# A change to a kernel

A Trainium2 kernel in raw Bass. Each change is traced through the code before it is run; then its result is given, and at the end why.

## The inputs

From the reference program:

~~~python
D_MODEL = 1024
BATCH = 1
SEQ = 2048
DEPTH = 1
N_MIXERS = 2
N_SSM_LAYERS = (DEPTH + N_MIXERS - 1) // N_MIXERS
N_ATTN_LAYERS = DEPTH // N_MIXERS
SSM_EXPAND = 2
SSM_D_INNER = SSM_EXPAND * D_MODEL
SSM_HEAD_DIM = 64
SSM_HEADS = SSM_D_INNER // SSM_HEAD_DIM
SSM_STATE = 128
SSM_GROUPS = 8
SSM_HEADS_PER_GROUP = SSM_HEADS // SSM_GROUPS
SSM_CONV = 4
SSM_CHUNK = 256
SSM_CONV_DIM = SSM_D_INNER + 2 * SSM_GROUPS * SSM_STATE
SSM_IN_DIM = SSM_D_INNER + SSM_CONV_DIM + SSM_HEADS
ATTN_HEADS = 16
ATTN_HEAD_DIM = D_MODEL // ATTN_HEADS
MOBA_BLOCK = 256
MOBA_TOPK = 3
Q_BLOCK = 128
N_EXPERTS = 32
N_EXPERT_GROUPS = 4
EXPERTS_PER_GROUP = N_EXPERTS // N_EXPERT_GROUPS
TOP_K = 2
D_EXPERT = 512
DEEPNORM_ALPHA = (2.0 * DEPTH) ** 0.25
DEEPNORM_BETA = (8.0 * DEPTH) ** -0.25
LN_EPS = 1e-5
RMS_EPS = 1e-5
NEG_INF = -1e30
kernel_name = "hybrid_ssd_moba_grouped_moe_deepnorm"
~~~

The reference program's inputs, by name, type and shape:

~~~text
x: float32 [1, 2048, 1024]
c: float32 [1, 1024]
w_ada: float32 [1, 1024, 6144]
b_ada: float32 [1, 6144]
ln_g: float32 [1, 2, 1024]
ln_b: float32 [1, 2, 1024]
ssm_w_in: float32 [1, 1024, 6176]
ssm_conv_w: float32 [1, 4, 4096]
ssm_conv_b: float32 [1, 4096]
ssm_dt_bias: float32 [1, 32]
ssm_a_log: float32 [1, 32]
ssm_d: float32 [1, 32]
ssm_norm_w: float32 [1, 2048]
ssm_w_out: float32 [1, 2048, 1024]
attn_w_qkv: float32 [0, 1024, 3072]
attn_w_o: float32 [0, 1024, 1024]
w_router: float32 [1024, 32]
b_router: float32 [32]
moe_w_gate: float32 [1, 32, 1024, 512]
moe_w_up: float32 [1, 32, 1024, 512]
moe_w_down: float32 [1, 32, 512, 1024]
~~~

## The kernel

This version passes the check below. Parts that the changes do not touch are left out, as marked.

~~~python
from contextlib import ExitStack
import concourse.bass as bass
from concourse import mybir
F32 = mybir.dt.float32
F32R = mybir.dt.float32r
I32 = mybir.dt.int32
ALU = mybir.AluOpType
ACT = mybir.ActivationFunctionType
AX = mybir.AxisListType
P = 128
D = 1024
SEQ = 2048
KK = D // P
TT = SEQ // P
DI = 2048
GROUPS = 8
STATE = 128
HEADS = 32
RH = HEADS // GROUPS
HD = 64
GW = RH * HD
SPAN = 512
SPANS = SEQ // SPAN
SUBS = SPAN // P
# ... lines 25 to 29 left out
TAPS = 4
CONV = 4
PARTS = CONV + 1
EXPERTS = 32
# ... lines 34 to 36 left out
ALPHA = 2.0 ** 0.25
EPS = 1e-5
MAXT = 64
NTAB = MAXT + 2
EARLY = 13
YTILES = DI // P
def in_loop(i, low=0, high=1 << 30):
    return not isinstance(i, int) or low <= i < high
def constants(nc, k, ctx):
    block = ctx.enter_context(nc.Block())
    @block.gpsimd
    def _(pool):
        nc.gpsimd.memset(k.ident[:], 0.0).then_inc(k.const_set, 1)
        nc.gpsimd.memset(k.ones[:], 1.0).then_inc(k.const_set, 1)
        nc.gpsimd.memset(k.mask[:], 1.0).then_inc(k.const_set, 1)
        nc.gpsimd.memset(k.below[:], 1.0).then_inc(k.const_set, 1)
        nc.gpsimd.memset(k.last_row[:], 0.0).then_inc(k.const_set, 1)
        nc.gpsimd.memset(k.negh[:], -0.5).then_inc(k.const_set, 1)
        nc.gpsimd.iota(k.tidx_i[:], pattern=[[1, P]], base=0, channel_multiplier=0).then_inc(k.const_set, 1)
        nc.gpsimd.iota(k.tok_i[:], pattern=[[P, TT]], base=0, channel_multiplier=1).then_inc(k.const_set, 1)
        nc.gpsimd.memset(k.eps[:], EPS).then_inc(k.const_set, 1)
        pool.wait_ge(k.const_set, 9)
        nc.gpsimd.affine_select(out=k.ident[:], in_=k.ident[:], compare_op=ALU.not_equal, fill=1.0, base=0,
                                pattern=[[-1, P]], channel_multiplier=1).then_inc(k.const_set, 1)
        nc.gpsimd.affine_select(out=k.mask[:], in_=k.mask[:], compare_op=ALU.is_ge, fill=0.0, base=0,
                                pattern=[[1, P]], channel_multiplier=-1).then_inc(k.const_set, 1)
        nc.gpsimd.affine_select(out=k.last_row[:], in_=k.last_row[:], compare_op=ALU.not_equal, fill=1.0,
                                base=1 - P, pattern=[[0, P]], channel_multiplier=1).then_inc(k.const_set, 1)
        nc.gpsimd.affine_select(out=k.below[:], in_=k.below[:], compare_op=ALU.is_gt, fill=0.0, base=0,
                                pattern=[[1, P]], channel_multiplier=-1).then_inc(k.const_set, 1)
        nc.gpsimd.tensor_copy(k.tidx[:], k.tidx_i[:]).then_inc(k.const_set, 1)
        nc.gpsimd.tensor_copy(k.tok[:], k.tok_i[:]).then_inc(k.const_set, 1)
        pool.wait_ge(k.const_set, 15)
def clear_semaphores(nc, k):
    with nc.Block() as block:
        @block.gpsimd
        def _(pool):
            for s in k.used:
                pool.sem_clear(s)
def stage(nc, k, build, *args):
    with ExitStack() as semaphores:
        k.used, k.semaphores = [], semaphores
        build(nc, k, *args)
        clear_semaphores(nc, k)
def modulated_input(nc, k):
    with ExitStack() as ctx:
        sb, ps, sem = k.makers(ctx)
# ... lines 84 to 94 left out
        bcol = sb("bcol", [P, 16], F32)
# ... lines 96 to 112 left out
        ada_rows = (acP, rowP)
        trP = [ps(f"trP{s}", [P, 512]) for s in range(4)]
        small_in, c_act, cs_ready = sem("small_in"), sem("c_act"), sem("cs_ready")
# ... lines 116 to 120 left out
        hm_out, dt_mm, chain, act_chain, ac_mm = (
            [sem(f"hm_out{b}") for b in range(2)], *(sem(n) for n in ("dt_mm", "chain", "act_chain", "ac_mm")))
        ac_tr, row_ready, row_out, x_used = sem("ac_tr"), sem("row_ready"), sem("row_out"), sem("x_used")
        end_mm = sem("end_mm")
        par_done = sem("par_done")
        block = ctx.enter_context(nc.Block())
        w_ada = k.d["w_ada"].rearrange("(kk p) n -> p kk n", p=P)
# ... lines 128 to 134 stand in the diff
            sp.dma_start(k.drow[:], k.d["d_skip"].partition_broadcast(P)).then_inc(small_in, 16)
            sp.dma_start(k.nwcol[:], k.d["norm_w"]).then_inc(small_in, 16)
            sp.dma_start(wdt[:], k.d["w_in"].rearrange("(kk p) n -> p kk n", p=P)[:, :, COL_DT:COL_DT + HEADS]
                         ).then_inc(small_in, 16)
            for s in range(NS):
                sp.dma_start(wa[s], w_ada[:, :, s * 512:(s + 1) * 512]).then_inc(wa_in[s], 16)
            for tb in range(TB):
                if tb + 2 < TB:
                    sp.wait_ge(x_used, tb + 1)
                    for j in range(4):
                        i = 4 * (tb % 2) + j
                        sp.dma_start(xt[i][:], k.d["x"][(8 + i) * P:(9 + i) * P, :]).then_inc(x_in[i], 16)
                sp.wait_ge(lo_ready, KK * (tb + 1))
                sp.dma_start(k.hmd[tb], hl[tb % 2][:].rearrange("p s k t -> p (s k t)").bitcast(F32)
                             ).then_inc(hm_out[tb % 2], 16)
            for b in range(2):
                sp.wait_ge(hm_out[b], 16 * TB // 2)
            sp.wait_ge(row_ready, 1)
            sp.dma_start(k.acd.rearrange("(q h) t -> h q t", h=P), acrow[:]).then_inc(row_out, 16)
            sp.wait_ge(row_out, 16)
        @block.scalar
        def _(act):
            act.wait_ge(small_in, 16 * 8)
            nc.scalar.activation(c_th[:], c_in[:], ACT.Tanh, scale=0.5).then_inc(c_act, 1)
# ... lines 159 to 161 left out
            for s in range(NS):
                act.wait_ge(ada_mm, s + 1)
                nc.scalar.copy(arow[:, s * 512:(s + 1) * 512], ada_rows[s % 2][0:1, :]).then_inc(arow_done, 1)
            for tb in range(TB):
                for kk in range(KK):
# ... lines 167 to 169 left out
                    nc.scalar.copy(hl[tb % 2][:, 0, kk, :], hf[tb % 2][:, kk, :]).then_inc(hi_ready, 1)
# ... lines 171 to 173 left out
                nc.scalar.copy(dts[:], dtP[0:HEADS, :]).then_inc(dts_done, 1)
            act.wait_ge(chain, 5)
            nc.scalar.activation(e[:], nv[:], ACT.Exp).then_inc(act_chain, 1)
            nc.scalar.activation(al[:], al[:], ACT.Exp).then_inc(act_chain, 1)
            act.wait_ge(chain, 6)
            nc.scalar.activation(ln[:], u[:], ACT.Ln).then_inc(act_chain, 1)
            act.wait_ge(chain, 15)
            nc.scalar.activation(k.tab[:, 2, :], k.tab[:, 1, :], ACT.Exp).then_inc(act_chain, 1)
            act.wait_ge(ac_tr, 1)
            nc.scalar.copy(acrow[:].rearrange("p q t -> p (q t)"), rowP[:]).then_inc(row_ready, 1)
            act.wait_ge(end_mm, 1)
            nc.scalar.activation(k.tab[:, 4, :], acP[:], ACT.Exp).then_inc(act_chain, 1)
            act.wait_ge(chain, 16)
            nc.scalar.activation(k.tab[:, 3, :], k.tab[:, 3, :], ACT.Exp).then_inc(act_chain, 1)
        @block.tensor
        def _(pe):
            pe.wait_ge(cs_ready, 1)
            for s in range(NS):
# ... lines 192 to 194 left out
                for kk in range(KK):
                    mm = nc.tensor.matmul(ada_rows[s % 2][0:1, :], k.cs[:, kk:kk + 1], wa[s][:, kk, :],
                                          start=kk == 0, stop=kk == KK - 1)
                mm.then_inc(ada_mm, 1)
# ... lines 199 to 202 left out
            def dt_product(tb, kk):
# ... lines 204 to 206 left out
                mm = nc.tensor.matmul(dtP[0:HEADS, :], wdt[:, kk, :], hf[tb % 2][:, kk, :],
                                      start=kk == 0, stop=kk == KK - 1)
                if kk == KK - 1:
                    mm.then_inc(dt_mm, 1)
# ... lines 211 to 231 left out
            pe.wait_ge(chain, 14)
            nc.tensor.matmul(acP[:], k.mask[:], dta[:], start=True, stop=True).then_inc(ac_mm, 1)
            pe.wait_ge(chain, 15)
# ... lines 235 to 239 left out
        def _(dve):
            count = [0]
            def link(ins):
                count[0] += 1
                ins.then_inc(chain, 1)
                dve.wait_ge(chain, count[0])
            dve.wait_ge(small_in, 16 * 8)
            nc.vector.tensor_scalar(k.par[:], k.par[:], 0.5, None, ALU.mult).then_inc(par_done, 1)
            nc.vector.tensor_scalar(k.nwcol[:], k.nwcol[:], 0.5, None, ALU.mult).then_inc(par_done, 1)
# ... lines 249 to 255 left out
            def low_part(tb, kk):
                dve.wait_ge(hi_ready, KK * tb + kk + 1)
                nc.vector.tensor_tensor(hl[tb % 2][:, 1, kk, :], hf[tb % 2][:, kk, :],
                                        hl[tb % 2][:, 0, kk, :].bitcast(F32), ALU.subtract).then_inc(lo_ready, 1)
# ... lines 260 to 307 left out
def mixer_steps(nc, k):
    with ExitStack() as ctx:
        sb, ps, sem = k.makers(ctx)
        PIECES = CONV + 2
# ... lines 312 to 319 left out
        w_hi = [w[:] for w in wc_hi] + [wz_hi[:, :, h * P:(h + 1) * P] for h in range(2)]
        w_lo = [w[:] for w in wc_lo] + [wz_lo[:, :, h * P:(h + 1) * P] for h in range(2)]
# ... lines 322 to 351 left out
        block = ctx.enter_context(nc.Block())
# ... lines 353 to 357 left out
        def cols(j, a=0, n=SUBS):
# ... lines 359 to 362 left out
        def _(sp):
# ... lines 364 to 374 left out
            def rows(i):
# ... lines 376 to 434 left out
        def _(pool):
            def products(j, h):
                part = cols(j, 2 * h, 2)
# ... lines 438 to 462 left out
            def root(j, h):
                part = slice(2 * h, 2 * h + 2)
# ... lines 465 to 476 left out
        def _(pe):
            def unit(i, m, half):
# ... lines 479 to 487 left out
                for q in range(12 * half, 12 * half + 12):
                    wp, hp, kk = order[q]
# ... lines 490 to 519 left out
            def turn_b(j):
# ... lines 521 to 526 left out
                for a in range(SUBS):
                    mm = nc.tensor.matmul(gp[:, a * P:(a + 1) * P], bx[:, a * P:(a + 1) * P],
# ... lines 529 to 601 left out
        def _(act):
# ... lines 603 to 615 left out
            def out_proj(i, m):
# ... lines 617 to 623 left out
                nc.scalar.activation(cv[m % 2][:], pj[m % 2][:], ACT.Identity, bias=par[:, TAPS:TAPS + 1],
                                     scale=par[:, TAPS - 1:TAPS]).then_inc(pj_read, 1)
# ... lines 626 to 658 left out
            def gates(i, h):
# ... lines 660 to 662 left out
                nc.scalar.activation(zs[i % 2][:, 2 * h:2 * h + 2].rearrange("p a n -> p (a n)"), pz[:], ACT.Tanh,
                                     scale=0.5).then_inc(zth_done, 1)
# ... lines 665 to 712 left out
        def _(dve):
            def low(n):
                dve.wait_ge(w_hi_s, n + 1)
                nc.vector.tensor_tensor(w_lo[n % PIECES], raw[n % RAW][:], w_hi[n % PIECES].bitcast(F32), ALU.subtract
                                        ).then_inc(w_lo_s, 1)
# ... lines 718 to 748 left out
            def segments(i):
                dve.wait_ge(ac_in, 16 * (i + 1))
                nc.vector.tensor_tensor(dec[:], dec[:], k.tab[:, 1, cols(i)].unsqueeze(2)
                                        .to_broadcast([P, SUBS * RH, P]), ALU.subtract).then_inc(diff, 1)
# ... lines 753 to 762 left out
            def weigh(j, a):
                part = dec[:, a * RH:(a + 1) * RH, :]
# ... lines 765 to 798 left out
            def ada(n):
# ... lines 800 to 811 left out
            for i in range(STEPS + 1):
# ... lines 813 to 859 left out
                    conv(i, 3)
                if j >= 0:
                    normed(j, 1)
# ... lines 863 to 960 stand in the diff
        rstd = sb("rstd", [P, 1])
        E, NE = EXPERTS, TT * EXPERTS
        rb = sb("rb", [P, E])
        mx, sm = sb("mx", [P, TT]), sb("sm", [P, TT])
        m1, m2 = (sb(n, [P, EARLY * EGROUPS]) for n in "m1 m2".split())
        op = [first, [ps(f"op1{n}", [P, 512]) for n in range(2)]]
        tp = [ps(f"tp{n}", [P, 512]) for n in range(2)]
# ... lines 968 to 973 stand in the diff
            "rb_in p_ready exp_q eq_ready pos_mm chain_q").split())
        (y_in, wr_in, hi_done, lo_done, o_mm, t_done, r_done, bn_done, mv_done, ve_done, rstd_done, nmr_done,
         xn_done, xa_out, ha_done, h2_done, h2_out, tr_done, ht_done, lg_mm, xm_done, xa_done) = (sem(n) for n in (
             "y_in wr_in yhi_done ylo_done o_mm t_done r_done bn_done mv_done ve_done rstd_done nmr_done "
             "xn_done xa_out ha_done h2_done h2_out trh_done ht_done lg_mm xm_done xa_done").split())
        x_in = sem("xo_in")
        block = ctx.enter_context(nc.Block())
# ... lines 981 to 988 left out
        def probs(n):
            return flat[:, 0:n * E] if n == EARLY else flat[:, NE:NE + n * E]
        def others(n):
# ... lines 992 to 999 stand in the diff
                sp.dma_start(yraw[:], k.ytd[bass.ds(i, 1)].rearrange("a p m t -> (a p) m t")
                             [:, half * HALF:(half + 1) * HALF, :]).then_inc(y_in, 16)
# ... lines 1002 to 1007 stand in the diff
                             .rearrange("a p n -> (a p) n")).then_inc(x_in, 16)
# ... lines 1009 to 1015 stand in the diff
            def step(i, b):
                pool.wait_ge(ve_done, i + 1)
                nc.gpsimd.tensor_tensor(rstd[:], ve[:], k.negh[:, 0:1], ALU.pow).then_inc(rstd_done, 1)
                pool.wait_ge(xn_done, i + 1)
                pool.wait_ge(ha_done, i + 1)
                nc.gpsimd.tensor_tensor(r[:], r[:], k.a1[:], ALU.mult).then_inc(xm_done, 1)
                pool.wait_ge(xm_done, i + 1)
                nc.gpsimd.tensor_tensor(r[:], r[:], k.b1[:], ALU.add).then_inc(xa_done, 1)
            loop(pool, step)
        @block.tensor
        def _(pe):
            def products(b, n):
                q = 0
                for yp, wp in ((yhi, w_hi), (yhi, w_lo), (ylo, w_hi)):
                    for m in range(YTILES):
                        mm = nc.tensor.matmul(op[b][n][:], yp[b][:, m, :], wp[:, m, n * 512:(n + 1) * 512],
# ... lines 1032 to 1037 stand in the diff
                    pe.wait_ge(ht_done, 2 * j)
                for n in range(2):
                    for q in range(4):
                        tr = nc.tensor.transpose(tp[n][:, q * P:(q + 1) * P],
                                                 h2[:, (4 * n + q) * P:(4 * n + q + 1) * P], k.ident[:])
                    tr.then_inc(tr_done, 1)
            def logits(j):
                pe.wait_ge(ht_done, 2 * (j + 1))
                if not in_loop(j, 1):
                    pe.wait_ge(wr_in, 16)
                if isinstance(j, int) and j >= EARLY:
                    pe.wait_ge(p_ready, 1)
                for kk in range(KK):
                    mm = nc.tensor.matmul(lgP[:, bass.ds(j * EXPERTS, EXPERTS)], h2t[:, kk, :], wr[:, kk, :],
                                          start=kk == 0, stop=kk == KK - 1)
# ... lines 1053 to 1058 stand in the diff
                        pe.wait_ge(t_done, 2 * (i - 1))
                    products(b, 0)
                if isinstance(i, int) and i == TT:
                    rank(0, EARLY)
# ... lines 1063 to 1068 left out
            def rank(t0, t1):
# ... lines 1070 to 1076 left out
                for t in range(t0, t1):
                    part = eq[:, t * E:(t + 1) * E]
                    if t + 1 < TT:
                        nc.tensor.matmul(position[:, (t + 1) * E:].rearrange("p (n e) -> p n e", e=E), k.ones[:],
                                         part.unsqueeze(1).to_broadcast([P, TT - 1 - t, E]), start=False,
                                         stop=t == TT - 2, skip_group_check=True)
# ... lines 1083 to 1098 stand in the diff
                    act.wait_ge(nmr_done, j + 1)
                    nc.scalar.activation(r[:], r[:], ACT.Identity, bias=nmr[:], scale=rstd[:]).then_inc(xn_done, 1)
                    act.wait_ge(h2_done, j + 1)
                    if in_loop(j, 1, TT):
                        act.wait_ge(h2_out, 16 * j)
                    act.dma_start(k.h2d[bass.ds(j * P, P), :], h2[:]).then_inc(h2_out, 16)
                    if in_loop(j, 1, TT):
                        act.wait_ge(lg_mm, j)
                    for n in range(2):
                        act.wait_ge(tr_done, 2 * j + n + 1)
                        nc.scalar.copy(h2t[:, 4 * n:4 * n + 4, :].rearrange("p q t -> p (q t)"), tp[n][:]
# ... lines 1110 to 1114 left out
                if in_loop(i, 0, TT - 1):
                    split(i + 1, 1 - b)
                if isinstance(i, int) and i == TT - 2:
                    power(0, EARLY)
            def power(r, n):
# ... lines 1120 to 1137 stand in the diff
                    dve.wait_ge(h2_out, 16 * j)
                for n in range(2):
                    dve.wait_ge(o_mm, 2 * j + n + 1)
                    nc.vector.tensor_tensor(h2[:, n * 512:(n + 1) * 512], op[jb][n][:],
                                            k.g1[:, n * 512:(n + 1) * 512], ALU.mult).then_inc(t_done, 1)
                dve.wait_ge(x_in, 16 * (j + 1))
                dve.wait_ge(t_done, 2 * (j + 1))
                nc.vector.scalar_tensor_tensor(out=r[:], in0=r[:], scalar=ALPHA, in1=h2[:], op0=ALU.mult,
# ... lines 1146 to 1158 left out
                nc.vector.tensor_tensor(h2[:], r[:], k.a2[:], ALU.mult).then_inc(ha_done, 1)
                dve.wait_ge(ha_done, j + 1)
                nc.vector.tensor_tensor(h2[:], h2[:], k.b2[:], ALU.add).then_inc(h2_done, 1)
            def step(i, b):
                if in_loop(i, 1):
# ... lines 1164 to 1169 stand in the diff
            v = nc.vector
            def link(ins):
                count[0] += 1
                ins.then_inc(chain, 1)
                dve.wait_ge(chain, count[0])
# ... lines 1175 to 1178 left out
            def rows(ap, m):
# ... lines 1180 to 1189 left out
            def choose(r, t0, n):
                dve.wait_ge(lg_mm, t0 + n)
                if r == 0:
                    dve.wait_ge(rb_in, 16)
                    dve.wait_ge(lo_done, 2 * TT)
                p, pm = probs(n), others(n)
                part = slice(t0 * E, (t0 + n) * E)
                oh1, oh2 = k.oh1[:, part], k.oh2[:, part]
# ... lines 1198 to 1200 left out
                a1, a2, ix, sums, hot = (t[:, 0:g4] for t in (m1, m2, i1, gs, gh))
                link(v.tensor_tensor(rows(p, E), rows(lgP[:, part], E), along(rb[:], n, E), ALU.add))
                link(v.tensor_reduce(m, rows(p, E), AX.X, ALU.max))
                v.tensor_tensor(rows(p, E), rows(p, E), over(m, n, E), ALU.subtract).then_inc(p_ready, 1)
# ... lines 1205 to 1208 left out
                first_max(rows(p, EPG), a1, g4, EPG, ix, rows(oh1, EPG))
                link(v.scalar_tensor_tensor(out=pm, in0=oh1, scalar=-4.0, in1=p, op0=ALU.mult, op1=ALU.add))
                first_max(rows(pm, EPG), a2, g4, EPG, ix, rows(oh2, EPG))
                link(v.tensor_tensor(sums, a1, a2, ALU.add))
                first_max(rows(sums, EGROUPS), m, n, EGROUPS, s, rows(hot, EGROUPS))
                for oh in (oh1, oh2):
                    link(v.tensor_tensor(rows(oh, EPG), rows(oh, EPG), over(hot, g4, EPG), ALU.mult))
                if r == 0:
                    link(v.memset(eq[:, n * E:], 0.0))
                v.tensor_tensor(eq[:, part], oh1, oh2, ALU.add).then_inc(eq_ready, 1)
                for a, g in ((a1, ga), (a2, gb)):
                    link(v.tensor_tensor(a, a, hot, ALU.mult))
                    link(v.tensor_reduce(g, rows(a, EGROUPS), AX.X, ALU.add))
                link(v.tensor_tensor(s, ga, gb, ALU.add))
# ... lines 1223 to 1229 stand in the diff
def experts(nc, k, first):
    with ExitStack() as ctx:
        sb, ps, sem = k.makers(ctx)
        FQ = FE // P
        GU = 4
        PIECES = GU + 2
# ... lines 1236 to 1239 left out
        xg = [sb(f"xg{b}", [P, D]) for b in range(2)]
# ... lines 1241 to 1244 left out
        g2 = sb("g2", [P, D])
        E = EXPERTS
        nt_i, lp_i = sb("nt_i", [P, E], I32), sb("lp_i", [1, 1], I32)
        nt, end, base, cmp = (sb(n, [P, E]) for n in "nt end base cmp".split())
        slf, pf, tf = (sb(n, [P, 2 * TT]) for n in "slf pf tf".split())
        sl_i, p_i, t_i = (sb(n, [P, 2 * TT], I32) for n in "sl_i p_i t_i".split())
        tok1, before = sb("tok1", [P, TT]), sb("before", [P, 1])
        te = sb("te", [P, 2])
        cand, pm = th[:], a[:]
# ... lines 1254 to 1258 left out
        yp = [ps(f"yp{n}", [P, 512]) for n in range(2)]
        ids_ready, ids_mm, lanes_done, marks_done, te_done, te_mm, table_ready, g2_in, chain = (sem(n) for n in (
            "ids_ready ids_mm lanes_done marks_done te_done te_mm table_ready g2_in chain_d").split())
        loaded = [sem(f"w_loaded{q}") for q in range(PIECES)]
        hi_done = [sem(f"w_hi_done{q}") for q in range(PIECES)]
        lo_done = [sem(f"w_lo_done{q}") for q in range(PIECES)]
# ... lines 1265 to 1270 left out
        block = ctx.enter_context(nc.Block())
# ... lines 1272 to 1281 left out
        def _(sp):
            def load(t, pieces):
# ... lines 1284 to 1288 left out
                for q in pieces:
# ... lines 1290 to 1295 left out
                    if in_loop(t, 1):
                        sp.wait_ge(lo_done[q], t)
                        sp.dma_start(raw[q][:], w, cond=fresh > 0).then_inc(loaded[q], 16)
                    else:
                        sp.dma_start(raw[q][:], w).then_inc(loaded[q], 16)
            def step(t, b):
                load(t + 1, range(GU))
# ... lines 1303 to 1309 stand in the diff
            if in_loop(t, 1):
                eng.wait_ge(used[q], t)
            eng.wait_ge(hi_done[q], t + 1)
            v.tensor_tensor(lo[q][:], raw[q][:], hi[q][:].bitcast(F32), ALU.subtract).then_inc(lo_done[q], 1)
        @block.gpsimd
        def _(pool):
            def fetch(t, b):
                if in_loop(t, 2):
                    pool.wait_ge(x_tr, 2 * (t - 1))
                    pool.sem_inc(k.passed, 1)
                nc.gpsimd.tensor_copy(ix[b][:], k.ids[:, bass.ds(t, 1)]).then_inc(ix_ready, 1)
                pool.wait_ge(ix_ready, t + 1)
                pool.sem_inc(k.passed, 1)
                nc.gpsimd.indirect_dma_start(out=xg[b][:], out_offset=None, in_=k.h2d[:],
                                             in_offset=bass.IndirectOffsetOnAxis(ap=ix[b][:], axis=0)
                                             ).then_inc(x_in[b], 16)
            def step(t, b):
                fetch(t + 2, b)
                low_part(pool, nc.gpsimd, 3, t + 1)
                if in_loop(t, 1):
                    low_part(pool, nc.gpsimd, 5, t)
            pool.wait_ge(ids_ready, 1)
            pool.sem_inc(k.passed, 1)
            fetch(0, 0)
            fetch(1, 1)
            low_part(pool, nc.gpsimd, 3, 0)
            low_part(pool, nc.gpsimd, 5, 0)
            last = loop(pool, step)
            for b in range(2):
                pool.wait_ge(x_in[b], 16 * (last + 2))
                pool.sem_inc(k.passed, 1)
        @block.tensor
        def _(pe):
# ... lines 1343 to 1351 left out
            def products(acc, l_hi, l_lo, first, q, start, stop):
                for kk in range(4):
                    for n, (l, r) in enumerate(((l_hi, lo[q]), (l_hi, hi[q]), (l_lo, hi[q]))):
                        mm = nc.tensor.matmul(acc[:], l[:, first + kk, :], r[:, kk, :], start=start and kk == 0 and n == 0,
                                              stop=stop and kk == 3 and n == 2)
                mm.then_inc(used[q], 1)
            def down(t):
                pe.wait_ge(ht_lo_done, t + 1)
                for n in range(2):
                    pe.wait_ge(lo_done[GU + n], t + 1)
# ... lines 1362 to 1367 left out
            def step(t, b):
# ... lines 1369 to 1371 left out
                for q in range(GU):
                    pe.wait_ge(lo_done[q], t + 1)
# ... lines 1374 to 1383 left out
            for c in range(2):
                pe.wait_ge(marks_done, c + 1)
                for t in range(TT):
                    if t % 8 == 0:
                        pe.wait_ge(lanes_done, 2 * c + t // 8 + 1)
                    mm = nc.tensor.matmul(yp[0][:, 0:NTAB], lanes[c][t // 8][:, t % 8, :], marks[c][:, t, :],
                                          start=c == 0 and t == 0, stop=c == 1 and t == TT - 1)
            mm.then_inc(ids_mm, 1)
            pe.wait_ge(te_done, 1)
            for n in range(2):
                mm = nc.tensor.matmul(yp[1][0:1, n * P:(n + 1) * P], te[:, n:n + 1], k.ident[:], start=True, stop=True)
            mm.then_inc(te_mm, 1)
# ... lines 1396 to 1399 left out
        def _(act):
            def high_part(q, t):
# ... lines 1402 to 1404 left out
                nc.scalar.copy(hi[q][:], raw[q][:]).then_inc(hi_done[q], 1)
# ... lines 1406 to 1415 left out
            def step(t, b):
# ... lines 1417 to 1420 left out
                nc.scalar.activation(th[:], gp[:], ACT.Tanh, scale=0.5).then_inc(th_done, 1)
# ... lines 1422 to 1443 left out
        def _(dve):
            def xt_low(t):
                for n in range(2):
# ... lines 1447 to 1449 left out
                    part = [v[:, 4 * n:4 * n + 4, :].rearrange("p q t -> p (q t)") for v in (xt_lo, xt_hi)]
# ... lines 1451 to 1494 left out
            def rows(ap, m):
# ... lines 1496 to 1516 left out
            for c in range(2):
# ... lines 1518 to 1521 left out
                for n in range(2):
                    half = pf[:, c * TT + 8 * n:c * TT + 8 * n + 8]
# ... lines 1524 to 1537 left out
            v.tensor_scalar(k.ids[:], yp[0][:, 0:NTAB], -1.0, 0.0, ALU.add, ALU.max).then_inc(ids_ready, 1)
            dve.wait_ge(te_mm, 1)
            link(v.tensor_copy(k.tile_expert[0:1, :], yp[1][0:1, 0:NTAB]))
            v.tensor_copy(k.fresh[0:1, :], yp[1][0:1, P:P + NTAB]).then_inc(table_ready, 1)
# ... lines 1542 to 1545 left out
            dve.wait_ge(g2_in, 16)
# ... lines 1547 to 1549 left out
def output(nc, k, out):
    with ExitStack() as ctx:
        sb, ps, sem = k.makers(ctx)
# ... lines 1553 to 1567 left out
        block = ctx.enter_context(nc.Block())
# ... lines 1569 to 1577 left out
        def _(sp):
            for row, src in ((lng, k.d["ln_g"][1]), (lnb, k.d["ln_b"][1])):
                sp.dma_start(row[:], src.partition_broadcast(P)).then_inc(row_in, 16)
            def load(i, s):
                if in_loop(i, R):
                    sp.wait_ge(r_done, i - R + 1)
                sp.dma_start(xa[s][:], k.xad[bass.ds(i, 1)].rearrange("a p n -> (a p) n")).then_inc(xa_in[s], 16)
            def step(i, s):
                if in_loop(i, 1):
                    sp.wait_ge(o_done, i)
                    b = (s - 1) % 2
                    sp.dma_start(out[bass.ds((i - 1) * P, P), :], o[b][:]).then_inc(stored[b], 16)
                if in_loop(i, 0, TT - R + 1):
                    load(i + R - 1, (s + R - 1) % R)
            for i in range(R - 1):
                load(i, i)
            loop(sp, step, 1)
            for b in range(2):
                sp.wait_ge(stored[b], 16 * TT // 2)
        @block.gpsimd
        def _(pool):
            def fetch(i, s):
                if in_loop(i, R):
                    pool.wait_ge(ms_done, i - R + 1)
                    pool.sem_inc(k.passed, 1)
                for dst, src in ((ia, k.slot_a), (ib, k.slot_b), (ga, k.gate_a), (gb, k.gate_b)):
                    nc.gpsimd.tensor_copy(dst[s][:], src[:, bass.ds(i, 1)]).then_inc(cols, 1)
                pool.wait_ge(cols, 4 * (i + 1))
                pool.sem_inc(k.passed, 1)
                for idx, y, arrived in ((ia, ya, ya_in), (ib, yb, yb_in)):
                    nc.gpsimd.indirect_dma_start(out=y[s][:], out_offset=None, in_=k.ysd[:],
                                                 in_offset=bass.IndirectOffsetOnAxis(ap=idx[s][:], axis=0)
                                                 ).then_inc(arrived[s], 16)
            def step(i, s):
                if in_loop(i, 1):
                    pool.wait_ge(ve_done, i)
                    if in_loop(i, 2):
                        pool.wait_ge(n_done, i - 1)
                    nc.gpsimd.tensor_tensor(rstd[:], ve[:], k.negh[:, 0:1], ALU.pow).then_inc(rstd_done, 1)
                if in_loop(i, 0, TT - R + 1):
                    fetch(i + R - 1, (s + R - 1) % R)
            for i in range(R - 1):
                fetch(i, i)
            loop(pool, step, 1)
        @block.scalar
        def _(act):
            def step(i, s):
                b = s % 2
                if in_loop(i, 0, TT):
                    act.wait_ge(ya_in[s], 16 * (i // R + 1))
                    act.wait_ge(cols, 4 * (i + 1))
                    if in_loop(i, 2):
                        act.wait_ge(r_done, i - 1)
                    nc.scalar.activation(m[b][:], ya[s][:], ACT.Copy, scale=ga[s][:]).then_inc(mg_done, 1)
                if in_loop(i, 1):
                    act.wait_ge(nmr_done, i)
                    nc.scalar.activation(r[1 - b][:], r[1 - b][:], ACT.Identity, bias=nmr[:], scale=rstd[:]
                                         ).then_inc(n_done, 1)
            loop(act, step, 1)
        @block.vector
        def _(dve):
            dve.wait_ge(row_in, 32)
# ... lines 1640 to 1678 left out
class Kit:
    def __init__(self, nc, d, ctx):
        self.nc, self.d, self.ctx = nc, d, ctx
        self.used, self.semaphores = [], ctx
        def scratch(name, shape, dt=F32):
            return nc.dram_tensor(name, shape, dt, kind="Internal").ap()
        self.hmd = scratch("hm_parts", (SPANS, P, 2 * KK * SPAN))
        self.acd = scratch("acum_rows", (TT * HEADS, P))
# ... lines 1687 to 1693 stand in the diff
        self.ones = sb("ones", [P, P])
        self.mask = sb("mask", [P, P])
        self.last_row = sb("last_row", [P, P])
        self.below = sb("below", [P, P])
# ... lines 1698 to 1704 left out
        self.ada = sb("ada_cols", [P, 4 * KK])
        self.par = sb("par", [P, GROUPS, CONV * (TAPS + 1)])
        self.drow = sb("drow", [P, HEADS])
        self.nwcol = sb("nwcol", [P, YTILES])
        self.const_set = sem("const_set")
        self.passed = sem("passed")
    def later(self):
        sb, _, _ = self.makers(self.ctx)
        self.oh1, self.oh2 = sb("oh1", [P, TT * EXPERTS]), sb("oh2", [P, TT * EXPERTS])
# ... lines 1714 to 1719 left out
    def makers(self, ctx):
        nc = self.nc
        return (lambda name, shape, dt=F32: ctx.enter_context(nc.sbuf_tensor(name, shape, dt)),
                lambda name, shape: ctx.enter_context(nc.psum_tensor(name, shape, F32)),
                self.semaphore)
    def semaphore(self, name):
        self.used.append(self.semaphores.enter_context(self.nc.semaphore(name)))
        return self.used[-1]
def program(nc, d, out, stop=9):
    with ExitStack() as ctx:
        k = Kit(nc, d, ctx)
        with ExitStack() as ctx1:
            constants(nc, k, ctx1)
        with ExitStack() as ctx1:
            sb, _, _ = k.makers(ctx1)
            k.tab = sb("tab", [P, 5, TT * HEADS])
            stage(nc, k, modulated_input)
            if stop > 0:
                stage(nc, k, mixer_steps)
        k.later()
        if stop > 1:
            with ExitStack() as ctx2:
                sb, ps, _ = k.makers(ctx2)
                first = [ps(f"op0{n}", [P, 512]) for n in range(2)]
                with ExitStack() as ctx3:
# ... lines 1745 to 1753 stand in the diff
            stage(nc, k, output, out)
    return k
def laid_out(inputs):
    import numpy as np
# ... lines 1758 to 1760 left out
    xs = wb[:, :DI].reshape(5, GROUPS, 2, P)
    bs = wb[:, DI:DI + GROUPS * STATE].reshape(5, GROUPS, 1, P)
    cc = wb[:, DI + GROUPS * STATE:].reshape(5, GROUPS, 1, P)
    par = np.concatenate([xs, bs, cc], 2).transpose(3, 1, 2, 0).reshape(P, GROUPS, CONV * 5)
# ... lines 1765 to 1771 stand in the diff
        "b_router": a["b_router"], "w_gate": a["moe_w_gate"][0], "w_up": a["moe_w_up"][0],
        "w_down": a["moe_w_down"][0],
    }
    return {n: np.ascontiguousarray(v) for n, v in r.items()}
def kernel(**inputs):
# ... lines 1777 to 1784 left out
    out = nc.dram_tensor("out", (SEQ, D), F32, kind="ExternalOutput").ap()
# ... lines 1786 to 1788 left out
~~~

## The check

Each version is built for the chip and then run in the instruction-level simulator with its race detector on. The run must end, and the outputs must be finite and agree with the reference within bounds. A version can fail by a data race, a semaphore race, a deadlock, NaN or inf, wrong values, a read of memory that it has not written, or a refusal by the build. The simulator fills memory that was never written with NaN and refuses most reads of bytes that still belong to an earlier tile. The race detector takes semaphore waits and drains, with what follows from them, as order. Queue order serves between TensorE's matmuls and transposes, except in the row-tile case below; on another engine it does not order a compute instruction's write after an earlier compute instruction's read, whatever the distance. It also counts as data races, when nothing orders them, two engines on one PSUM bank and 32-partition quadrant, reads included; two matmuls from different row tiles of one tiling mode into one bank and quadrant; and two Pool instructions in which different Q7 cores both read or both write the same 16 partitions, the cores being counted from each operand's start partition. A wait on an engine's compute instruction covers its earlier compute instructions. Most reads of SBUF or PSUM bytes last written under another tensor's name are refused, padding included.

## Change 1, to the kernel above

~~~diff
--- before.py
+++ after.py
@@ -128,7 +128,7 @@
         @block.sync
         def _(sp):
             sp.dma_start(c_in[:], k.d["c_cols"]).then_inc(small_in, 16)
-            sp.dma_start(bcol[:], k.d["b_ada_cols"]).then_inc(small_in, 16)
+            sp.dma_start(bcol[:], k.d["b_ada_cols"][:, 0:16]).then_inc(small_in, 16)
             sp.dma_start(k.par[:], k.d["conv_par"]).then_inc(small_in, 16)
             sp.dma_start(dtb[:], k.d["dt_bias"].partition_broadcast(P)).then_inc(small_in, 16)
             sp.dma_start(al[:], k.d["a_log"].partition_broadcast(P)).then_inc(small_in, 16)
@@ -863,98 +863,17 @@
                 if here:
                     next_low(i, 3)
                     gate_by_sigmoid(i, 3)
-def row_vectors(nc, k, w_hi, w_lo):
-    with ExitStack() as ctx:
-        sb, ps, sem = k.makers(ctx)
-        NW = 6
-        wraw = [sb(f"wo_raw{b}", [P, D]) for b in range(NW)]
-        diag = [sb(f"diag{b}", [P, 512]) for b in range(2)]
-        t = sb("row_tmp", [P, D])
-        rp = [ps(f"rp{b}", [P, 512]) for b in range(2)]
-        rows = [row[:, n * 512:(n + 1) * 512] for row in (k.g1, k.b2, k.a2) for n in range(2)]
-        rows += [k.oh1[:], k.oh2[:]]
-        NR = len(rows)
-        bias_in, diag_done, row_mm, row_out, g2_out, chain = (sem(n) for n in (
-            "bias_in diag_done row_mm row_full g2_out chain_r").split())
-        wo_in = [sem(f"wo_in{b}") for b in range(NW)]
-        hi_done, lo_done = sem("wo_hi_done"), sem("wo_lo_done")
-        block = ctx.enter_context(nc.Block())
-        @block.sync
-        def _(sp):
-            for m in range(NW):
-                sp.dma_start(wraw[m][:], k.d["w_out"][m * P:(m + 1) * P, :]).then_inc(wo_in[m], 16)
-            for n, row in enumerate(rows):
-                sp.dma_start(row, k.d["b_ada"][0, 2 * D + n * 512:2 * D + (n + 1) * 512].partition_broadcast(P)
-                             ).then_inc(bias_in, 16)
-            sp.dma_start(k.a1[:], k.d["ln_g"][0].partition_broadcast(P)).then_inc(bias_in, 16)
-            sp.dma_start(k.b1[:], k.d["ln_b"][0].partition_broadcast(P)).then_inc(bias_in, 16)
-            for m in range(NW, YTILES):
-                sp.wait_ge(lo_done, m - NW + 1)
-                sp.dma_start(wraw[m % NW][:], k.d["w_out"][m * P:(m + 1) * P, :]).then_inc(wo_in[m % NW], 16)
-            sp.wait_ge(row_out, NR)
-            for n, row in enumerate((k.oh1, k.oh2)):
-                sp.dma_start(k.g2d[:, n * 512:(n + 1) * 512], row[0:1, :]).then_inc(g2_out, 16)
-            sp.wait_ge(g2_out, 32)
-        @block.scalar
-        def _(act):
-            def spread(s):
-                if s >= 2:
-                    act.wait_ge(row_mm, s - 1)
-                for q in range(4):
-                    nc.scalar.activation(diag[s % 2][:, q * P:(q + 1) * P], k.ident[:], ACT.Copy,
-                                         scale=k.ada[:, 4 * s + q:4 * s + q + 1]).then_inc(diag_done, 1)
-            spread(0)
-            spread(1)
-            for m in range(YTILES):
-                act.wait_ge(wo_in[m % NW], 16 * (m // NW + 1))
-                nc.scalar.activation(w_hi[:, m, :], wraw[m % NW][:], ACT.Copy, scale=k.nwcol[:, m:m + 1]
-                                     ).then_inc(hi_done, 1)
-                if m + 2 < NR:
-                    spread(m + 2)
-        @block.tensor
-        def _(pe):
-            for s in range(NR):
-                pe.wait_ge(diag_done, 4 * (s + 1))
-                if s >= 2:
-                    pe.wait_ge(row_out, s - 1)
-                nc.tensor.matmul(rp[s % 2][:], k.ones[:], diag[s % 2][:], start=True, stop=True).then_inc(row_mm, 1)
-        @block.vector
-        def _(dve):
-            def low(m):
-                dve.wait_ge(hi_done, m + 1)
-                nc.vector.scalar_tensor_tensor(out=w_lo[:, m, :], in0=wraw[m % NW][:], scalar=k.nwcol[:, m:m + 1],
-                                               in1=w_hi[:, m, :].bitcast(F32), op0=ALU.mult, op1=ALU.subtract
-                                               ).then_inc(lo_done, 1)
-            def row(s):
-                dve.wait_ge(row_mm, s + 1)
-                nc.vector.scalar_tensor_tensor(out=rows[s], in0=rp[s % 2][:], scalar=0.0 if s // 2 == 1 else 1.0,
-                                               in1=rows[s], op0=ALU.add, op1=ALU.add).then_inc(row_out, 1)
-            low(0)
-            low(1)
-            dve.wait_ge(bias_in, 16 * (NR + 2))
-            for s in range(NR):
-                row(s)
-                low(2 + s)
-            dve.wait_ge(row_out, NR)
-            nc.vector.tensor_tensor(t[:], k.a2[:], k.b1[:], ALU.mult).then_inc(chain, 1)
-            low(10)
-            dve.wait_ge(chain, 1)
-            nc.vector.tensor_tensor(k.b2[:], k.b2[:], t[:], ALU.add).then_inc(chain, 1)
-            nc.vector.tensor_tensor(k.a2[:], k.a2[:], k.a1[:], ALU.mult).then_inc(chain, 1)
-            low(11)
-            dve.wait_ge(chain, 3)
-            for v in (k.a1, k.b1):
-                nc.vector.tensor_scalar(v[:], v[:], ALPHA, None, ALU.mult).then_inc(chain, 1)
-            for m in range(12, YTILES):
-                low(m)
-            dve.wait_ge(chain, 5)
-def out_projection(nc, k, w_hi, w_lo, lgP, first):
+def out_projection(nc, k, lgP, first):
     with ExitStack() as ctx:
         sb, ps, sem = k.makers(ctx)
         HALF = YTILES // 2
+        AHEAD = 6
+        w_hi, w_lo = sb("wo_hi", [P, YTILES, D], F32R), sb("wo_lo", [P, YTILES, D], F32R)
         yraw = sb("yraw", [P, HALF, P])
-        yhi = [sb(f"yhi{b}", [P, YTILES, P], F32R) for b in range(2)]
-        ylo = [sb(f"ylo{b}", [P, YTILES, P], F32R) for b in range(2)]
+        with ExitStack() as early:
+            wraw = [k.makers(early)[0](f"wo_raw{b}", [P, D]) for b in range(4)]
+        (yhi1, ylo1), (yhi0, ylo0) = ([sb(f"{n}{b}", [P, YTILES, P], F32R) for n in ("yhi", "ylo")] for b in (1, 0))
+        yhi, ylo = (yhi0, yhi1), (ylo0, ylo1)
         r, h2, h2t = sb("r", [P, D]), sb("h2", [P, D]), sb("h2t", [P, KK, P])
         wr = sb("w_router", [P, KK, EXPERTS])
         bst, mv, ve, nmr = sb("bst", [P, 2, 6]), sb("mv", [P, 2]), sb("ve", [P, 1]), sb("nmr", [P, 1])
@@ -968,6 +887,12 @@
         cand = ps("cand", [P, 512])
         position, total = first
         flat = yraw[:].rearrange("p m t -> p (m t)")
+        wraw = [w[:] for w in wraw + [r, h2]]
+        turned, adab = h2t[0:4 * KK, 0, :], rb
+        mixed = h2t[:].rearrange("p q t -> p (q t)")
+        wo_in = [sem(f"wo_in{b}") for b in range(AHEAD)]
+        (bias_in, wo_hi_done, wo_lo_done, cols_ready, rows_tr, rows_out, rows_set, row_in, mix) = (sem(n) for n in (
+            "bias_in wo_hi_done wo_lo_done cols_ready rows_tr rows_out rows_set row_in mix").split())
         eq = flat[:, 0:NE]
         gs, gh, i1 = (flat[:, (2 * E + n * EGROUPS) * EARLY:(2 * E + (n + 1) * EGROUPS) * EARLY] for n in range(3))
         rb_in, p_ready, exp_done, eq_ready, pos_mm, chain = (sem(n) for n in (
@@ -992,8 +917,10 @@
             return flat[:, n * E:2 * n * E] if n == EARLY else flat[:, NE + n * E:NE + 2 * n * E]
         @block.sync
         def _(sp):
-            sp.dma_start(wr[:], k.d["w_router"].rearrange("(kk p) e -> p kk e", p=P)).then_inc(wr_in, 16)
-            sp.dma_start(rb[:], k.d["b_router"].partition_broadcast(P)).then_inc(rb_in, 16)
+            def load_w(m):
+                if m >= AHEAD:
+                    sp.wait_ge(wo_lo_done, m - AHEAD + 1)
+                sp.dma_start(wraw[m % AHEAD], k.d["w_out"][m * P:(m + 1) * P, :]).then_inc(wo_in[m % AHEAD], 16)
             def load_y(i, half):
                 if half or in_loop(i, 1):
                     sp.wait_ge(lo_done, 2 * i + half)
@@ -1002,6 +929,8 @@
             def step(i, b):
                 if in_loop(i, 0, TT - 1):
                     load_y(i + 1, 0)
+                if not in_loop(i, 1):
+                    sp.wait_ge(wo_lo_done, YTILES)
                 if in_loop(i, 1):
                     sp.wait_ge(xa_out, 16 * i)
                 sp.dma_start(r[:], k.d["x"].rearrange("(a p) n -> a p n", p=P)[bass.ds(i, 1)]
@@ -1009,7 +938,18 @@
                 if in_loop(i, 0, TT - 1):
                     load_y(i + 1, 1)
             load_y(0, 0)
+            for m in range(AHEAD):
+                load_w(m)
             load_y(0, 1)
+            for m in range(AHEAD, YTILES):
+                load_w(m)
+            for row, src in ((k.a1, "ln_g"), (k.b1, "ln_b")):
+                sp.dma_start(row[:], k.d[src][0].partition_broadcast(P)).then_inc(row_in, 16)
+            sp.wait_ge(rows_out, 16)
+            for row, n in ((k.g1, 0), (k.b2, 1), (k.a2, 2)):
+                sp.dma_start(row[:], k.adad[n].partition_broadcast(P)).then_inc(row_in, 16)
+            sp.dma_start(wr[:], k.d["w_router"].rearrange("(kk p) e -> p kk e", p=P)).then_inc(wr_in, 16)
+            sp.dma_start(rb[:], k.d["b_router"].partition_broadcast(P)).then_inc(rb_in, 16)
             loop(sp, step)
         @block.gpsimd
         def _(pool):
@@ -1032,6 +972,16 @@
                                               start=q == 0, stop=q == 3 * YTILES - 1)
                         q += 1
                 mm.then_inc(o_mm, 1)
+            def first_products():
+                for m in range(YTILES):
+                    pe.wait_ge(lo_done, 2 if m >= HALF else 1)
+                    pe.wait_ge(wo_lo_done, m + 1)
+                    for q, (yp, wp) in enumerate(((yhi, w_hi), (yhi, w_lo), (ylo, w_hi))):
+                        for n in range(2):
+                            mm = nc.tensor.matmul(op[0][n][:], yp[0][:, m, :], wp[:, m, n * 512:(n + 1) * 512],
+                                                  start=m == 0 and q == 0, stop=m == YTILES - 1 and q == 2)
+                            if m == YTILES - 1 and q == 2:
+                                mm.then_inc(o_mm, 1)
             def turn(j):
                 pe.wait_ge(h2_done, j + 1)
                 if in_loop(j, 1):
@@ -1053,6 +1003,9 @@
                 mm.then_inc(lg_mm, 1)
             def step(i, b):
                 here, before = in_loop(i, 0, TT), in_loop(i, 1, TT + 1)
+                if not in_loop(i, 1):
+                    first_products()
+                    return
                 if here:
                     pe.wait_ge(lo_done, 2 * (i + 1))
                     if in_loop(i, 2):
@@ -1083,16 +1036,26 @@
                     mm = nc.tensor.matmul(total[:, 0:E], k.ones[:], part, start=t == 0, stop=t == TT - 1,
                                           skip_group_check=True)
                 mm.then_inc(pos_mm, 1)
+            pe.wait_ge(cols_ready, 3)
+            nc.tensor.transpose(cand[0:4 * KK, 0:P], k.ada[:], k.ident[:]).then_inc(rows_tr, 1)
             loop(pe, step, 1)
             rank(EARLY, TT)
         @block.scalar
         def _(act):
+            def split_half(i, b, half):
+                act.wait_ge(y_in, 16 * (2 * i + half + 1))
+                if half == 0 and in_loop(i, 2):
+                    act.wait_ge(o_mm, 2 * (i - 1))
+                nc.scalar.copy(yhi[b][:, half * HALF:(half + 1) * HALF, :], yraw[:]).then_inc(hi_done, 1)
             def split(i, b):
+                if not in_loop(i, 2):
+                    act.wait_ge(wo_lo_done, YTILES)
                 for half in range(2):
-                    act.wait_ge(y_in, 16 * (2 * i + half + 1))
-                    if half == 0 and in_loop(i, 2):
-                        act.wait_ge(o_mm, 2 * (i - 1))
-                    nc.scalar.copy(yhi[b][:, half * HALF:(half + 1) * HALF, :], yraw[:]).then_inc(hi_done, 1)
+                    split_half(i, b, half)
+            def high_w(m):
+                act.wait_ge(wo_in[m % AHEAD], 16 * (m // AHEAD + 1))
+                nc.scalar.activation(w_hi[:, m, :], wraw[m % AHEAD], ACT.Copy, scale=k.nwcol[:, m:m + 1]
+                                     ).then_inc(wo_hi_done, 1)
             def step(i, b):
                 j = i - 1
                 if in_loop(j, 0, TT):
@@ -1120,18 +1083,45 @@
                 act.wait_ge(p_ready, r + 1)
                 p = probs(n)
                 nc.scalar.activation(p, p, ACT.Exp).then_inc(exp_done, 1)
-            split(0, 0)
+            act.dma_start(adab[:], k.d["b_ada_cols"][:, 2 * KK:]).then_inc(bias_in, 16)
+            act.wait_ge(rows_tr, 1)
+            nc.scalar.copy(turned, cand[0:4 * KK, 0:P]).then_inc(rows_set, 1)
+            act.wait_ge(rows_set, 1)
+            act.dma_start(k.adad.rearrange("r (q t) -> (r q) t", t=P), turned).then_inc(rows_out, 16)
+            split_half(0, 0, 0)
+            for m in range(AHEAD):
+                high_w(m)
+            split_half(0, 0, 1)
+            for m in range(AHEAD, YTILES):
+                high_w(m)
             loop(act, step, 1)
             act.wait_ge(xa_out, 16 * TT)
             act.wait_ge(h2_out, 16 * TT)
         @block.vector
         def _(dve):
+            def low_half(i, b, half):
+                dve.wait_ge(hi_done, 2 * i + half + 1)
+                part = slice(half * HALF, (half + 1) * HALF)
+                nc.vector.tensor_tensor(ylo[b][:, part, :], yraw[:], yhi[b][:, part, :].bitcast(F32), ALU.subtract
+                                        ).then_inc(lo_done, 1)
             def low(i, b):
                 for half in range(2):
-                    dve.wait_ge(hi_done, 2 * i + half + 1)
-                    part = slice(half * HALF, (half + 1) * HALF)
-                    nc.vector.tensor_tensor(ylo[b][:, part, :], yraw[:], yhi[b][:, part, :].bitcast(F32), ALU.subtract
-                                            ).then_inc(lo_done, 1)
+                    low_half(i, b, half)
+            def low_w(m):
+                dve.wait_ge(wo_hi_done, m + 1)
+                nc.vector.scalar_tensor_tensor(out=w_lo[:, m, :], in0=wraw[m % AHEAD], scalar=k.nwcol[:, m:m + 1],
+                                               in1=w_hi[:, m, :].bitcast(F32), op0=ALU.mult, op1=ALU.subtract
+                                               ).then_inc(wo_lo_done, 1)
+            def mix_rows():
+                dve.wait_ge(row_in, 16 * 5)
+                nc.vector.tensor_tensor(mixed, k.a2[:], k.b1[:], ALU.mult).then_inc(mix, 1)
+                dve.wait_ge(mix, 1)
+                nc.vector.tensor_tensor(k.b2[:], k.b2[:], mixed, ALU.add).then_inc(mix, 1)
+                nc.vector.tensor_tensor(k.a2[:], k.a2[:], k.a1[:], ALU.mult).then_inc(mix, 1)
+                dve.wait_ge(mix, 3)
+                for v in (k.a1, k.b1):
+                    nc.vector.tensor_scalar(v[:], v[:], ALPHA, None, ALU.mult).then_inc(mix, 1)
+                dve.wait_ge(mix, 5)
             def tile(j, jb):
                 if in_loop(j, 1):
                     dve.wait_ge(tr_done, 2 * j)
@@ -1164,6 +1154,8 @@
                     tile(i - 1, 1 - b)
                 if in_loop(i, 0, TT - 1):
                     low(i + 1, 1 - b)
+                if not in_loop(i, 1):
+                    mix_rows()
                 if isinstance(i, int) and i == TT - 2:
                     choose(0, 0, EARLY)
             count = [0]
@@ -1223,7 +1215,17 @@
                 link(v.reciprocal(s, s))
                 for g in (ga, gb):
                     link(v.tensor_tensor(g, g, s, ALU.mult))
-            low(0, 0)
+            dve.wait_ge(bias_in, 16)
+            for cols, one in ((slice(0, KK), 1.0), (slice(KK, 2 * KK), 0.0), (slice(2 * KK, 4 * KK), 1.0)):
+                nc.vector.scalar_tensor_tensor(out=k.ada[:, cols], in0=k.ada[:, cols], scalar=one,
+                                               in1=adab[:, cols], op0=ALU.add, op1=ALU.add
+                                               ).then_inc(cols_ready, 1)
+            low_half(0, 0, 0)
+            for m in range(AHEAD):
+                low_w(m)
+            low_half(0, 0, 1)
+            for m in range(AHEAD, YTILES):
+                low_w(m)
             loop(dve, step, 1)
             choose(1, EARLY, TT - EARLY)
             dve.wait_ge(pos_mm, 2)
@@ -1303,7 +1305,7 @@
                 if in_loop(t, 1):
                     load(t, range(GU, PIECES))
             load(0, range(PIECES))
-            sp.dma_start(g2[:], k.g2d[0].partition_broadcast(P)).then_inc(g2_in, 16)
+            sp.dma_start(g2[:], k.adad[3].partition_broadcast(P)).then_inc(g2_in, 16)
             sp.wait_ge(x_in[0], 16)
             loop(sp, step)
         def low_part(eng, v, q, t):
@@ -1687,7 +1689,7 @@
         self.ytd = scratch("y_t", (TT, P, YTILES, P))
         self.xad = scratch("alpha_x1", (TT, P, D))
         self.h2d = scratch("hm2", (SEQ, D))
-        self.g2d = scratch("g2_row", (1, D))
+        self.adad = scratch("ada_rows_d", (4, D))
         self.ysd = scratch("expert_out", (MAXT * P, D))
         sb, _, sem = self.makers(ctx)
         self.ident = sb("ident", [P, P])
@@ -1745,9 +1747,7 @@
                     sb, ps, _ = k.makers(ctx3)
                     lgP = ps("lgP", [P, TT * EXPERTS])
                     k.g1, k.a1, k.b1, k.a2, k.b2 = (sb(n, [P, D]) for n in "g1 a1 b1 a2 b2".split())
-                    w_hi, w_lo = sb("wo_hi", [P, YTILES, D], F32R), sb("wo_lo", [P, YTILES, D], F32R)
-                    stage(nc, k, row_vectors, w_hi, w_lo)
-                    stage(nc, k, out_projection, w_hi, w_lo, lgP, first)
+                    stage(nc, k, out_projection, lgP, first)
                 if stop > 2:
                     stage(nc, k, experts, first)
         if stop > 4:
@@ -1765,7 +1765,7 @@
     r = {
         "x": a["x"][0], "c_cols": a["c"].reshape(KK, P).T, "w_ada": a["w_ada"][0][:, :2 * D],
         "w_ada_t": a["w_ada"][0][:, 2 * D:].T, "c_row": a["c"],
-        "b_ada_cols": a["b_ada"][0, :2 * D].reshape(16, P).T, "b_ada": a["b_ada"],
+        "b_ada_cols": a["b_ada"][0].reshape(6 * KK, P).T,
         "ln_g": a["ln_g"][0], "ln_b": a["ln_b"][0], "w_in": a["ssm_w_in"][0], "conv_par": par,
         "dt_bias": a["ssm_dt_bias"][0], "a_log": a["ssm_a_log"][0], "d_skip": a["ssm_d"][0],
         "norm_w": a["ssm_norm_w"][0].reshape(YTILES, P).T, "w_out": a["ssm_w_out"][0], "w_router": a["w_router"],
~~~

### Trace

1. Hunks in order.
 - `bcol` loads `b_ada_cols[:, 0:16]`.
 - `row_vectors` goes, and with it `rp`, `diag`, `row_tmp` and the `g2d` store.
 - `out_projection` now owns `w_hi`/`w_lo`, places four `wo_raw` tensors under `yhi1`/`ylo1`, and adds `r` and `h2` as raw slots 4 and 5. `turned` and `mixed` are views of `h2t`; `adab` is `rb`. There are six `wo_in` and nine other new semaphores.
 - SP gains `load_w`, the row loads, and later loads of `wr` and `rb`.
 - PE gains `first_products` and one transpose into `cand`.
 - ACT gains `split_half`, `high_w` and the store to `adad`.
 - DVE gains `low_half`, `low_w`, `mix_rows` and the bias add.
 - `g2` reads `adad[3]`; `adad` is (4, D); `b_ada_cols` becomes [128, 48] and `b_ada` goes.

2. Values of the modulation rows. Old row s used `k.ada[:, 4 * s + q]` at position q*128+p, so column c, partition p is element c*128+p. New `b_ada_cols[p, c]` is b_ada[c*128+p], and columns 16 to 47 start at 2D, as the old bias did. `adab` is [128, 32], which matches. The old additive scalar was 0.0 for s = 2, 3 (b2), else 1.0; the new one is 0.0 for columns 8 to 15, else 1.0. The transpose gives row c, column p, and "r (q t) -> (r q) t" with t=128 puts c = 8r+q. Rows 0, 1, 2, 3 go to g1, b2, a2, g2, the old assignment. Values agree.

3. The chain that makes `adad`. ACT issues the `adab` DMA (`bias_in` 16); DVE waits 16 and does three adds on disjoint columns (`cols_ready` 3). PE waits 3 and transposes into `cand[0:32, 0:128]`, fp32 with `k.ident`. ACT waits `rows_tr` 1, copies, waits `rows_set` 1, and stores (`rows_out` 16). SP waits 16 before reading `adad`. Each DMA read follows a full completion count, as the Trainium skill's DMA page requires. PSUM has op0 2, op1 2, tp 2, lgP 1, cand 1: eight banks, none new. Contraction is over 128 partitions, so no second row tile appears.

4. Does anything overwrite `turned` or `adab` too soon? SP loads `rb` after `wait_ge(rows_out, 16)`, which follows DVE's read through `cols_ready`, `rows_tr` and `rows_set`. `mixed` covers the bytes of `turned`; DVE writes it after `wait_ge(row_in, 16 * 5)`. Two ln rows plus three adad rows make 80, and the last three were issued after `rows_out`. The store's read is therefore finished. ACT later writes `h2t` after `tr_done`, which needs `h2_done`, which DVE issues after its `mix` waits.

5. Is `mix_rows` ordered inside? The product a2*b1 is mix 1 and is awaited; b2 and a2 updates are mix 2 and 3; wait 3 precedes scaling a1 and b1, whose readers were those products; wait 5 ends it. The formulas equal the removed ones. Pool reads a1 and b1 after `ha_done`, set later by DVE. No gap is left by the removed `chain` waits.

6. Startup trips, looking for a cycle. SP: y(0,0), w0 to w5, then y(0,1) waits `lo_done` 1. ACT splits half 0 (`y_in` 16), DVE lowers it, giving 1. ACT does high 0 to 5, then half 1 at `y_in` 32; DVE does low 0 to 5 and then waits `hi_done` 2. Load w6 waits `wo_lo_done` 1, w11 waits 6, w15 waits 10, all by earlier `low_w`. `wo_in[0]` is awaited at 16, 32, 48 for m = 0, 6, 12, with one DMA in flight at a time per slot. After that SP waits `rows_out`, produced before any of ACT's weight work. Nothing waits in a circle.

7. Step 0. SP waits `lo_done` 2 for y(1,0), then `wo_lo_done` 16, loads x into `r`, then y(1,1) waits `lo_done` 3. ACT `split(1, 1)` waits 16 and takes `y_in` 48. DVE `low(1, 1)` gives 3, then 4 after `y_in` 64, then `mix_rows`. That runs through.

8. The aliased bytes. Four `wo_raw` of 4096 bytes are 16384; `yhi1` plus `ylo1` are 8192 each, 16384. Does `yhi1` overwrite a raw slot still read? `if not in_loop(i, 2): act.wait_ge(wo_lo_done, YTILES)` runs for i = 1 before the first write, covering DVE reads and, through `wo_hi_done`, ACT's own. Does DVE's `ylo1` write follow its own reads by queue only? It waits `hi_done` 3, which ACT raises after seeing `wo_lo_done` 16, so a semaphore orders it. Both tensors are wholly written, half by half, before PE reads them at `lo_done` 4, so no byte is read under the old name. Whether a freed tensor's handle may still be indexed is the builder's affair and is not shown to be refused.

9. Slots `r` and `h2`. SP's x load waits `wo_lo_done` 16. DVE's first `h2` write waits `o_mm` 1, and PE raises that only after `wait_ge(wo_lo_done, 16)`. Closed by those two waits.

10. `first_products`. m = 0 waits `lo_done` 1 and `wo_lo_done` 1; m = 8 waits 2 and 9; m = 15 waits 2 and 16. Start is at m=0, q=0 for each n, stop at m=15, q=2. The two groups are interleaved but sit in separate tensors of a whole bank each, so by the Trainium skill's PSUM page one group's first matmul does not clear the other's bits. `o_mm` rises to 2, as the two old calls made it. `return` skips the rest of step 0; part of that tail is left out, but `before` is false there. At i = 2, `t_done` 2 guards op[0] and `o_mm` 2 guards yhi0.

11. Space and leftovers. `out_projection` holds the same big tensors as before, with w_hi and w_lo moved in and raw slots aliased, so its peak does not rise. `oh1`/`oh2` are written by `choose` before use. `adad` was awaited before the stage ended, so `experts` reads it complete. New semaphores enter through `sem` and are cleared with the rest. Other uses of `b_ada` would sit in left-out lines.

12. No fault was found. The riskiest access is the `ylo1`/`yhi1` write over raw weight slots, closed by ACT's `wo_lo_done` wait of 16. The forecast is that the version passes, with some doubt over the unseen lines and the freed handles.

Verdict before the run: it passes the check (chance of passing: 83 in 100).

### Result

The version passed the check. It also gave the right result on a Trainium2 chip.

## Why change 1 passed

A near version was refused by the build:

~~~text
AssertionError: ran out of SBUF while allocating tensor m1 (dt.float32[128, 52]); need 208B, have 0B (base=229344, top=229344)
  line 79, in stage: build(nc, k, *args)
  line 883, in out_projection: m1, m2 = (sb(n, [P, EARLY * EGROUPS]) for n in "m1 m2".split())
  line 883, in <genexpr>: m1, m2 = (sb(n, [P, EARLY * EGROUPS]) for n in "m1 m2".split())
  line 1723, in <lambda>: return (lambda name, shape, dt=F32: ctx.enter_context(nc.sbuf_tensor(name, shape, dt)),
~~~

From that version to this one:

~~~diff
--- before.py
+++ after.py
@@ -871,6 +871,8 @@
         w_hi, w_lo = sb("wo_hi", [P, YTILES, D], F32R), sb("wo_lo", [P, YTILES, D], F32R)
         yraw = sb("yraw", [P, HALF, P])
-        yhi = [sb(f"yhi{b}", [P, YTILES, P], F32R) for b in range(2)]
-        ylo = [sb(f"ylo{b}", [P, YTILES, P], F32R) for b in range(2)]
+        with ExitStack() as early:
+            wraw = [k.makers(early)[0](f"wo_raw{b}", [P, D]) for b in range(4)]
+        (yhi1, ylo1), (yhi0, ylo0) = ([sb(f"{n}{b}", [P, YTILES, P], F32R) for n in ("yhi", "ylo")] for b in (1, 0))
+        yhi, ylo = (yhi0, yhi1), (ylo0, ylo1)
         r, h2, h2t = sb("r", [P, D]), sb("h2", [P, D]), sb("h2t", [P, KK, P])
         wr = sb("w_router", [P, KK, EXPERTS])
@@ -879,5 +881,4 @@
         E, NE = EXPERTS, TT * EXPERTS
         rb = sb("rb", [P, E])
-        turned, adab = sb("ada_rows", [4 * KK, P]), sb("ada_bias", [P, 4 * KK])
         mx, sm = sb("mx", [P, TT]), sb("sm", [P, TT])
         m1, m2 = (sb(n, [P, EARLY * EGROUPS]) for n in "m1 m2".split())
@@ -887,6 +888,6 @@
         position, total = first
         flat = yraw[:].rearrange("p m t -> p (m t)")
-        wraw = [y[1][:, n * HALF:(n + 1) * HALF, :].rearrange("p m t -> p (m t)").bitcast(F32)
-                for y in (yhi, ylo) for n in range(2)] + [r[:], h2[:]]
+        wraw = [w[:] for w in wraw + [r, h2]]
+        turned, adab = h2t[0:4 * KK, 0, :], rb
         mixed = h2t[:].rearrange("p q t -> p (q t)")
         wo_in = [sem(f"wo_in{b}") for b in range(AHEAD)]
@@ -1085,7 +1086,7 @@
             act.dma_start(adab[:], k.d["b_ada_cols"][:, 2 * KK:]).then_inc(bias_in, 16)
             act.wait_ge(rows_tr, 1)
-            nc.scalar.copy(turned[:], cand[0:4 * KK, 0:P]).then_inc(rows_set, 1)
+            nc.scalar.copy(turned, cand[0:4 * KK, 0:P]).then_inc(rows_set, 1)
             act.wait_ge(rows_set, 1)
-            act.dma_start(k.adad.rearrange("r (q t) -> (r q) t", t=P), turned[:]).then_inc(rows_out, 16)
+            act.dma_start(k.adad.rearrange("r (q t) -> (r q) t", t=P), turned).then_inc(rows_out, 16)
             split_half(0, 0, 0)
             for m in range(AHEAD):
~~~

The tightest point is SBUF. `out_projection` keeps its former long-lived tensors, with `wo_hi` and `wo_lo` moved in, so every new scratch tensor must fit in what was left or, as the four `wo_raw` tensors do, share bytes with another tensor.

The near version gave the bias adds and turned rows their own tensors, `sb("ada_rows", [4 * KK, P])` and `sb("ada_bias", [P, 4 * KK])`: 512 B and 128 B per partition, 640 B. The message shows the space gone at `m1`: 208 B needed, 0 left, top 229344. `m1` and `m2` need 416 B, so freeing 640 B leaves 224 B before any rounding.

The line that keeps it right is `turned, adab = h2t[0:4 * KK, 0, :], rb`, which allocates nothing. The message supplies the limit; the byte counts come from the code.

Borrowing makes order necessary. `sp.wait_ge(rows_out, 16)` stands before the real `rb` load, and `rows_out` follows the DVE read of `adab` through `cols_ready`, `rows_tr` and `rows_set`. `dve.wait_ge(row_in, 16 * 5)` stands before `mixed` overwrites `turned`; three of those five loads are issued after `rows_out`. The full 16 means the store has landed, as the Trainium skill's DMA page states. A version without these waits was not run.

The trace in hindsight. The forecast was right. Step 11 decided the space question: the same long-lived tensors, none added, so the peak does not rise. It compared lists and formed no total; the near version's message shows how little room there was. Step 4 closed the price of the borrowing, the order on `rb` and `h2t`.



The run settles two open doubts for this build and simulator: indexing `wraw` after its `early` scope closed (step 8), and other uses of `b_ada` in left-out lines (step 11). Steps 10 and 11 leaned in part on left-out lines.

To carry over. When a change adds scratch to a stage whose SBUF is nearly full, add the new tensors' bytes per partition to the peak; where they borrow a later tensor's bytes instead, trace the wait between the last borrowed read and the owner's first write.
